# A change to a kernel

A Trainium2 kernel in Tile. Each change is traced through the code before it is run; then its result is given, and at the end why.

## The inputs

From the reference program:

~~~python
D_MODEL = 2048
BATCH = 1
SEQ = 256
DEPTH = 1
CHUNK = 64
D_MIX = D_MODEL
D_MLSTM = D_MIX // 2
MLSTM_HEADS = 4
MLSTM_HEAD_DIM = D_MLSTM // MLSTM_HEADS
D_RGLRU = D_MIX - D_MLSTM
RG_BLOCKS = 8
RG_BLOCK_DIM = D_RGLRU // RG_BLOCKS
CONV_WIDTH = 4
RG_C = 8.0
D_FF = 5632
FFN_WEIGHT = 0.5
ALPHA = float((2 * DEPTH) ** 0.25)
BETA = float((8 * DEPTH) ** -0.25)
LN_EPS = 1e-5
N_SUBLAYERS = 3
IN_COLS = 4 * D_MLSTM + 2 * MLSTM_HEADS + 2 * D_RGLRU
kernel_name = "hybrid_mlstm_rglru_macaron_block"
_drawn_inputs = setup_inputs
def setup_inputs(seed: int = 0) -> dict:
    key = jax.random.key(seed)
    ks = jax.random.split(key, 24)
    nrm = jax.random.normal
    f32 = jnp.float32
    x = nrm(ks[0], (BATCH, SEQ, D_MODEL), f32)
    c = nrm(ks[1], (BATCH, D_MODEL), f32)
    w_ada = nrm(ks[2], (DEPTH, D_MODEL, N_SUBLAYERS * 3 * D_MODEL), f32) * D_MODEL ** -0.5
    b_ada = 0.01 * nrm(ks[3], (DEPTH, N_SUBLAYERS * 3 * D_MODEL), f32)
    ffn1_w13 = nrm(ks[4], (DEPTH, D_MODEL, 2 * D_FF), f32) * D_MODEL ** -0.5
    ffn1_w2 = nrm(ks[5], (DEPTH, D_FF, D_MODEL), f32) * (D_FF ** -0.5 * BETA)
    w_in = nrm(ks[6], (DEPTH, D_MODEL, IN_COLS), f32) * D_MODEL ** -0.5
    f_start = 4 * D_MLSTM + MLSTM_HEADS
    b_in = 0.01 * nrm(ks[7], (DEPTH, IN_COLS), f32)
    b_in = b_in.at[:, f_start:f_start + MLSTM_HEADS].add(
        jnp.linspace(3.0, 6.0, MLSTM_HEADS, dtype=f32))
    mlstm_norm_g = 1.0 + 0.02 * nrm(ks[8], (DEPTH, MLSTM_HEADS, MLSTM_HEAD_DIM), f32)
    rg_conv_w = nrm(ks[9], (DEPTH, CONV_WIDTH, D_RGLRU), f32) * CONV_WIDTH ** -0.5
    rg_conv_b = 0.01 * nrm(ks[10], (DEPTH, D_RGLRU), f32)
    rg_wa = nrm(ks[11], (DEPTH, RG_BLOCKS, RG_BLOCK_DIM, RG_BLOCK_DIM), f32) * RG_BLOCK_DIM ** -0.5
    rg_ba = 0.01 * nrm(ks[12], (DEPTH, D_RGLRU), f32)
    rg_wx = nrm(ks[13], (DEPTH, RG_BLOCKS, RG_BLOCK_DIM, RG_BLOCK_DIM), f32) * RG_BLOCK_DIM ** -0.5
    rg_bx = 0.01 * nrm(ks[14], (DEPTH, D_RGLRU), f32)
    a_pow = jax.random.uniform(ks[15], (DEPTH, D_RGLRU), f32, 0.9, 0.999)
    p = a_pow ** (1.0 / RG_C)
    rg_lambda = jnp.log(p) - jnp.log1p(-p)
    w_out = nrm(ks[16], (DEPTH, D_MIX, D_MODEL), f32) * (D_MIX ** -0.5 * BETA)
    ffn2_w13 = nrm(ks[17], (DEPTH, D_MODEL, 2 * D_FF), f32) * D_MODEL ** -0.5
    ffn2_w2 = nrm(ks[18], (DEPTH, D_FF, D_MODEL), f32) * (D_FF ** -0.5 * BETA)
    ln_g = 1.0 + 0.02 * nrm(ks[19], (DEPTH, N_SUBLAYERS, D_MODEL), f32)
    ln_b = 0.01 * nrm(ks[20], (DEPTH, N_SUBLAYERS, D_MODEL), f32)
    return {"x": x, "c": c, "w_ada": w_ada, "b_ada": b_ada,
            "ffn1_w13": ffn1_w13, "ffn1_w2": ffn1_w2,
            "w_in": w_in, "b_in": b_in, "mlstm_norm_g": mlstm_norm_g,
            "rg_conv_w": rg_conv_w, "rg_conv_b": rg_conv_b,
            "rg_wa": rg_wa, "rg_ba": rg_ba, "rg_wx": rg_wx, "rg_bx": rg_bx,
            "rg_lambda": rg_lambda, "w_out": w_out,
            "ffn2_w13": ffn2_w13, "ffn2_w2": ffn2_w2,
            "ln_g": ln_g, "ln_b": ln_b}
def setup_inputs(seed=0):
    import zlib
    import numpy as np
    out = dict(_drawn_inputs(seed))
    spreads = {}
    factors = {'b_ada': 4.294,
     'mlstm_norm_g': 8.0,
     'rg_conv_b': 8.0,
     'rg_ba': 8.0,
     'rg_bx': 8.0,
     'ln_b': 2.912}
    for name, (base, spread) in spreads.items():
        noise = np.random.default_rng([zlib.crc32(name.encode()), seed]).standard_normal(out[name].shape)
        drawn = base * np.exp(spread * noise) if base else spread * noise
        out[name] = __import__('jax').numpy.asarray(drawn.astype(out[name].dtype))
    for name, factor in factors.items():
        out[name] = (out[name] * factor).astype(out[name].dtype)
    return out
~~~

## The kernel

This version passes the check below. Parts that the changes do not touch are left out, as marked.

~~~python
from contextlib import ExitStack, contextmanager
from itertools import chain
import numpy as np
import concourse.bass as bass
import concourse.tile as tile
from concourse import mybir
from concourse._compat import with_exitstack
from concourse.masks import make_identity
F32 = mybir.dt.float32
F32R = mybir.dt.float32r
AF = mybir.ActivationFunctionType
ALU = mybir.AluOpType
P = 128
D = 2048
S = 256
KT = D // P
NT = S // P
# ... lines 18 to 22 left out
RG_C = 8.0
ALPHA = float(2.0 ** 0.25)
EPS = 1e-5
GRP = 8
STAGES = (3, 4, 4, 5)
RAMP = 24
KEPT = 3
EARLY = ((0, 0), (0, 1), (1, 0), (1, 1))
RAMP_RATE = (1.0, 0.8, 1.0, 0.6)
FFN1_RATE = 0.88
MIX_RATE = 0.5
FFN2_RATE = (0.8, 0.3)
SLOT = 2176
DOUBLE = ()
BY_DMA = ()
class Held:
    def __init__(self, tile):
        self.tile = tile
    def __getitem__(self, key):
        if isinstance(self.tile, list):
            p, t, c = key
            return self.tile[t][p, c]
        return self.tile[key]
@with_exitstack
def block_kernel(ctx: ExitStack, tc: tile.TileContext, a: dict, out: bass.AP):
    nc = tc.nc
    cst = ctx.enter_context(tc.tile_pool(name="cst", bufs=1))
    big = ctx.enter_context(tc.tile_pool(name="big", bufs=1))
    wp = ctx.enter_context(tc.tile_pool(name="wp", bufs=1))
    psp = ctx.enter_context(tc.tile_pool(name="psp", bufs=8, space=bass.MemoryType.PSUM))
    sm = ctx.enter_context(tc.tile_pool(name="sm", bufs=4))
    ph = ctx.enter_context(tc.tile_pool(name="ph", bufs=1))
    def slot(name, dtype=F32):
        return ph.tile([P, SLOT], dtype, tag="slot", bufs=6, name=name)
    def spare():
        return [slot(w, F32R)[:, 0:2048] for w in ("sh", "sl")]
# ... lines 59 to 64 stand in the diff
        if wide[0] and n_raw[0] % 3 == 0:
            return slot(name)[:, 0:D]
        return wp.tile([P, 2048], F32, tag="raw", bufs=4, name=name)
    credit = [0.0, 0.0]
    fine = [False]
    def load(src, name, into=None, raw=None):
        tick()
        raw = raw or raw_tile("r" + name)
        queue().dma_start(raw, src)
        return raw, name, into
    def split(tile, act, low):
        raw, name, into = tile
        hi, lo = into() if into else [wp.tile([P, 2048], F32R, tag=w, bufs=3, name=w[0] + name) for w in ("hi", "lo")]
        step = 512 if fine[0] else 2048
        cols = [slice(c, c + step) for c in range(0, 2048, step)]
        for w in cols:
            act.copy(cut(hi, w), like(raw[:, w], hi))
        for w in cols:
            low.tensor_sub(cut(lo, w), like(raw[:, w], lo), cut(hi, w).bitcast(F32))
        return hi, lo
    def load_w(src, name, into=None):
        return split(load(src, name, into), nc.scalar, nc.vector)
    def cut(t, w):
        return t[:, w] if len(t.shape) == 2 else t[:, w.start // P:w.stop // P, :]
    def like(ap, t):
        return ap if len(t.shape) == 2 else ap.rearrange("p (a b) -> p a b", b=P)
    class Pinned:
        def __init__(self, engine):
            self.engine = engine
            self.last = None
        def __getattr__(self, op):
            def issue(*args, **kw):
                self.last = getattr(self.engine, op)(*args, **kw)
                tc.keep_in_program_order(self.last)
                return self.last
            return issue
    V, A, G, T, Q = (Pinned(e) for e in (nc.vector, nc.scalar, nc.gpsimd, nc.tensor, nc.sync))
    def queue():
        return Q if wide[0] else nc.sync
    @contextmanager
    def behind():
        with ExitStack() as stack:
            for e in (V, A, G):
                stack.enter_context(tc.issue_after(e.last.ins))
            yield
    ident = cst.tile([P, P], F32, name="ident")
    make_identity(nc, ident)
    mhalf = cst.tile([P, 1], F32, name="mhalf")
    nc.gpsimd.memset(mhalf, -0.5)
    def rows_of(ps, col):
        for k in range(4):
            T.matmul(ps[:, k * P:(k + 1) * P], col[:, k:k + 1].to_broadcast([P, P]), ident, start=True, stop=True)
    def idle(ps, n):
        for _ in range(n):
            T.matmul(ps[:, 0:P], ident, ident, start=True, stop=True)
    def row_tile(name):
        return big.tile([P, D], F32, tag="row", bufs=2, name=name)
    scb = row_tile("scb")
    sc = cst.tile([P, KT], F32, name="sc")
    nc.scalar.dma_start(sc, a["c"])
    nc.scalar.activation(sc, sc, AF.Silu)
    c_rows = [bank(f"pc{n}") for n in range(4)]
    idle(c_rows[3], 9)
    for n in range(4):
        rows_of(c_rows[n], sc[:, 4 * n:4 * n + 4])
    def tokens(name):
        return big.tile([P, NT, D], F32, tag="x", name=name)
    x = Held(tokens("x0"))
    u2 = big.tile([P, KT, 2, S], F32R, name="u2")
    uh, ul = u2[:, :, 0, :], u2[:, :, 1, :]
    badac = cst.tile([P, 3, 3, KT], F32, name="badac")
    adac = cst.tile([P, 3, 3, KT], F32, name="adac")
    modc = adac[:, :, 0:2, :]
    gate = Held(row_tile("gate0"))
    dr = ctx.enter_context(tc.tile_pool(name="dr", bufs=1, space=bass.MemoryType.DRAM))
    rowd = dr.tile([KT, P], F32, name="rowd")
    xd = dr.tile([P, NT, D], F32, name="xd")
# ... lines 142 to 148 stand in the diff
            queue().dma_start(raw[:, c], a["w_ada"][i][:, c])
        for n, c in enumerate(cs):
            to = adac[:, s, j, kt:kt + 1] if n == parts - 1 else sc[:, n:n + 1]
            vec.tensor_tensor_reduce(raw[:, c], raw[:, c], scb[:, c], 1.0, base, ALU.mult, ALU.add, to)
            base = to
    def ada_until(s, j, kt):
        while any(key == (s, j, kt) for _, key in todo):
            ada_tile(V if wide[0] else nc.vector)
    def tick():
        credit[0] += credit[1]
        while todo and credit[0] >= 1.0:
            credit[0] -= 1.0
            ada_tile(V if wide[0] else nc.vector)
    def gate_rows(s, weight):
        ps = bank(f"adag{s}")
        nc.tensor.transpose(ps[0:KT, 0:P], adac[:, s, 2, :], ident)
        row = sm.tile([KT, P], F32, tag="grow", bufs=1, name=f"grow{s}")
        nc.scalar.mul(row, ps[0:KT, 0:P], weight)
        nc.gpsimd.dma_start(rowd, row)
        if s == 2:
            gate.tile = row_tile("gate2")
        nc.gpsimd.dma_start(gate[:, :], rowd.rearrange("a b -> (a b)").rearrange("(o n) -> o n", o=1).to_broadcast([P, D]))
    def rstd_of(var, name):
        v = sm.tile([P, 1], F32, tag="ve", name="ve" + name)
        nc.gpsimd.tensor_scalar_add(v, var, EPS)
        r = sm.tile([P, 1], F32, tag="rs", name="rs" + name)
        nc.gpsimd.tensor_tensor(r, v, mhalf, op=ALU.pow)
        return r
    def modulate(s, ns, k0, k, act=nc.scalar, vec=nc.vector, kept=None):
        for kt in range(k0, k0 + k, 2):
            w = min(2, k0 + k - kt)
            ps = bank(f"tu{s}_{kt}")
            for j in range(w):
                for t in range(NT):
                    nc.tensor.transpose(ps[:, j * S + t * P:j * S + (t + 1) * P],
                                        ns[t][:, (kt + j) * P:(kt + j + 1) * P], ident)
            u = sm.tile([P, 2, S], F32, tag="u", bufs=2, name=f"u{s}_{kt}")
            if kept is not None:
                kept.extend(u[:, j, :] for j in range(w))
# ... lines 188 to 192 left out
            end = vec.tensor_sub(ul[:, kt:kt + w, :], u[:, 0:w, :], uh[:, kt:kt + w, :].bitcast(F32))
        return cast, end
    def ln_rows(s):
        gb = []
        for w in ("ln_g", "ln_b"):
            r = raw_tile(f"{w}{s}")
            nc.sync.dma_start(r, a[w][s:s + 1, :].to_broadcast([P, D]))
            gb.append(r)
# ... lines 201 to 209 left out
    def mov_t(ps, hl, acth, actl, k0, t, first, last, pe=nc.tensor, **kw):
        hi, lo = hl
        tk = slice(t * P, (t + 1) * P)
        for j in range(4):
# ... lines 214 to 217 left out
            end = pe.matmul(o, actl[:, k0 + j, tk], cut(hi, w), start=False, stop=last and j == 3, **kw)
        return end
    def mov_u(ps, hl, k, t, first, last, between=lambda: None, both=True):
# ... lines 221 to 228 left out
        if both:
            mov_low(ps, hl, k, t, last)
    def mov_low(ps, hl, k, t, last=False):
        o = like(ps, hl[0])
        for j in range(4):
            w = slice(j * 512, (j + 1) * 512)
            T.matmul(o, ul[:, 4 * k + j, t * P:(t + 1) * P], cut(hl[0], w), start=False, stop=last and j == 3)
    def mov_w(pss, hl, acth, actl, k0, first, last, pe=nc.tensor):
        for t in range(NT):
            end = mov_t(pss[t], hl, acth, actl, k0, t, first, last, pe)
        return end
# ... lines 240 to 243 left out
    def residual(s, t, n, y, sts, add=None):
# ... lines 245 to 247 left out
        (add or (nc.gpsimd if sts else nc.vector)).tensor_add(x[:, t, c], x[:, t, c], g)
# ... lines 249 to 253 left out
    def rstd_in_order(var, nm, sign=1.0):
        v = sm.tile([P, 1], F32, tag="ve", name="ve" + nm)
        G.tensor_scalar(v, var, sign, EPS, op0=ALU.mult, op1=ALU.add)
# ... lines 257 to 259 left out
    def boundary(s, ps, hls, order, mm, sts, following, gated=False):
        cs = [slice(c, c + 512) for c in range(0, D, 512)]
# ... lines 262 to 271 left out
        def products(t):
            for n in order[t]:
                if (t, n) not in ps:
                    ps[t, n] = bank(f"tl{s}{t}{n}")
                end = mm(ps[t, n], t, n)
            return end
        def take(t, n):
            gy = ps[t, n]
            if not gated:
                gy = sm.tile([P, 512], F32, tag="gy", bufs=2, name=f"gy{s}{t}{n}")
                V.tensor_mul(gy, ps[t, n], gate[:, cs[n]])
                yield
            V.tensor_add(x[:, t, cs[n]], x[:, t, cs[n]], gy)
            yield
            V.bn_stats(sts[t][:, n, :], x[:, t, cs[n]])
            yield
        def norm(t, early={}):
            mv = sm.tile([P, 2], F32, tag="mv", name=f"mvp{s}{t}")
            V.bn_aggr(mv, sts[t].rearrange("p a b -> p (a b)"))
# ... lines 291 to 299 left out
            for n, c in enumerate(cs):
                if n in early:
                    continue
                V.scalar_tensor_tensor(x[:, t, c], x[:, t, c], mv[:, 0:1], g[:, c], op0=ALU.subtract, op1=ALU.mult)
                yield
            for n in sorted(range(4), key=lambda n: n in early):
                c = cs[n]
                if following:
                    V.scalar_tensor_tensor(x[:, t, c], x[:, t, c], r, b[:, c], op0=ALU.mult, op1=ALU.add,
                                           accum_out=sq[:, 0, n:n + 1])
                    junk = sm.tile([P, 512], F32, tag="gy" if t else "u", bufs=2, name=f"junk{s}{t}{n}")
                    A.activation(junk, x[:, t, c], AF.Square, bias=sbs, scale=D ** -0.5,
                                 accum_out=sq[:, 1, n:n + 1])
                else:
                    V.scalar_tensor_tensor(x[:, t, c], early.get(n, x[:, t, c]), r, b[:, c], op0=ALU.mult, op1=ALU.add)
                    nc.sync.dma_start(out[t * P:(t + 1) * P, c], x[:, t, c])
                yield
            if following:
                tot = tots[t] = sm.tile([P, 4], F32, tag="tot", bufs=2, name=f"tot{s}{t}")
                V.tensor_reduce(tot[:, 0:2], sq, op=ALU.add, axis=mybir.AxisListType.X)
                V.tensor_scalar(tot[:, 2:3], tot[:, 0:1], 1.0 / D, sb, op0=ALU.mult, op1=ALU.add)
                V.scalar_tensor_tensor(tot[:, 3:4], tot[:, 2:3], tot[:, 2:3], tot[:, 1:2], op0=ALU.mult,
# ... lines 322 to 327 left out
                yield
        def n_of(t, n, k, on_vector):
            m, r, nb = mrb[t]
            if on_vector:
                V.tensor_scalar(n[:, cs[k]], x[:, t, cs[k]], m, r, op0=ALU.add, op1=ALU.mult)
            else:
                A.activation(n[:, cs[k]], x[:, t, cs[k]], AF.Identity, bias=nb, scale=r)
        def turned(t, n, k):
            pt = bank(f"tu{s}{t}_{k}")
# ... lines 337 to 339 left out
        def u_of(t, pt, k, u=None, js=range(4)):
            if u is None:
                u = sm.tile([P, 4, P], F32, tag="u", bufs=2, name=f"u{s}{t}_{k}")
# ... lines 343 to 346 left out
        def u_high(t, u, k, on_vector=False):
            to = uh[:, 4 * k:4 * k + 4, t * P:(t + 1) * P]
            if on_vector:
                V.tensor_copy(to, u)
            else:
                A.copy(to, u)
        def u_low(t, u, k):
            tk = slice(t * P, (t + 1) * P)
            V.tensor_sub(ul[:, 4 * k:4 * k + 4, tk], u, uh[:, 4 * k:4 * k + 4, tk].bitcast(F32))
        def whole_t(ps, raw, u, j, first, last):
            T.matmul(ps, u[:, j, :], raw[:, cs[j]], start=first, stop=last)
        def place(name):
            return [wp.tile([P, 2048], F32R, tag=w, bufs=3, name=w[0] + name) for w in ("hi", "lo")]
        def high(raw, hl, i0=0, i1=4):
            for c in cs[i0:i1]:
                A.copy(cut(hl[0], c), like(raw[:, c], hl[0]))
        def low(raw, hl):
            for c in cs:
                V.tensor_sub(cut(hl[1], c), like(raw[:, c], hl[1]), cut(hl[0], c).bitcast(F32))
        def warm(ps, col):
            T.matmul(ps, col.to_broadcast([P, P]), gate[:, 0:512], start=True, stop=True)
        def takes(t, ns):
            for n in ns:
                yield from take(t, n)
        def run(steps, m=100):
            for _ in range(m):
                if next(steps, steps) is steps:
                    return
        mrb, sums, tots = {}, {}, {}
        if not following:
            early = {n: bank(f"tz{s}{n}") for n in (0, 1)}
            for n in early:
                V.tensor_mul(x[:, 1, cs[n]], x[:, 1, cs[n]], g[:, cs[n]])
        products(0)
        for k in ready:
            fw[k] = split(fw[k], nc.scalar, V)
        run(takes(0, order[0]))
        end = products(1)
        if not following:
            run(norm(0))
            with tc.issue_after(end.ins):
# ... lines 388 to 393 left out
        A.mul(sb, sb, -1.0 / D)
        A.mul(sbs, sb, D ** -0.5)
# ... lines 396 to 410 left out
        n0 = slot(f"n{s}0")[:, 0:D]
        n1 = slot(f"n{s}1")[:, 0:D]
        raws = {k: slot(f"f{nm}{k}")[:, 0:D] for k in fill}
# ... lines 414 to 429 left out
        for j in range(4):
            u_of(0, pt[0], 0, us[0], (j,))
            V.tensor_copy(uh[:, j, 0:P], us[0][:, j, :])
# ... lines 433 to 437 left out
        for k in (1, 2, 3):
            us[k] = u_of(0, pt[k], k, un.get(k))
# ... lines 440 to 459 left out
        for i, (ps, raw, k, j, first, last) in enumerate(whole):
# ... lines 461 to 463 left out
            for n in {turn_at: (0,), turn_at + 1: (1, 3)}.get(i, ()):
                turn(1, n1, n)
            whole_t(ps, raw, un[k], j, first, last)
# ... lines 467 to 501 left out
        nxt.append(([ps0, ps1], nps, more_hl, raws))
    def met(passed, src, nm):
        _, ps, hl, raws = passed
        pss = [ps, bank(f"{nm}b1")]
        alone = [k for k in range(4) if k not in raws]
        for k in range(4):
            if k:
                hl = split((raws[k], f"{nm}b{k}", None), nc.scalar, nc.vector) if k in raws else load_w(src[k], f"{nm}b{k}")
# ... lines 510 to 515 left out
    def ffn(s, w13, w2, start, following):
        yacc = [slot(f"yacc{t}")[:, 0:D] for t in range(NT)]
        groups = [list(range(g, min(g + GRP, NFF))) for g in range(0, NFF, GRP)]
        hts = {}
        to_turn = []
# ... lines 521 to 524 left out
        def new_h(gi):
            hts[gi] = [slot(f"{w}{gi}", F32R)[:, 0:GRP * S].rearrange("p (a b) -> p a b", a=GRP) for w in ("hth", "htl")]
        def rows_block(b):
            i = 8 * (b - b0)
            pg = [bank(f"fg{s}{b}{t}") for t in range(NT)]
            for k in range(4):
                end = mov_w(pg, load_w(w13[i + k], f"fg{s}_{b}{k}"), uh, ul, k * 4, k == 0, k == 3)
                if k in (1, 2):
                    turn_one(end)
            pv = [bank(f"fv{s}{b}{t}") for t in range(NT)]
            for k in range(4):
                mov_w(pv, load_w(w13[i + 4 + k], f"fv{s}_{b}{k}"), uh, ul, k * 4, k == 0, k == 3)
# ... lines 537 to 540 left out
        def swiglu(b, t, g, v):
            sg = sm.tile([P, 512], F32, tag="u", bufs=2, name=f"sg{s}{b}{t}")
            nc.scalar.activation(sg, g, AF.Silu)
            nc.vector.tensor_mul(sg, sg, v)
            to_turn.append((b, t, sg))
        def turn_one(end):
            if not to_turn:
                return
            b, t, sg = to_turn.pop(0)
# ... lines 550 to 553 left out
            with tc.issue_after(end.ins):
# ... lines 555 to 561 left out
        room = [r[:, 512 * i:512 * (i + 1)] for r in (*yacc, gate, x[:, 0, :], x[:, 1, :]) for i in range(4)]
        part = {}
        for b in range(RAMP // 4):
            if b != KEPT:
                for p in range(2):
                    part[b, p] = [room.pop(0) for _ in range(NT)]
        def ramp(ns):
            kept = {}
            n_w = k0 = 0
            made = ()
            ns, turned, spent, rest = ns()
            for st, k in enumerate(STAGES):
                credit[:] = 0.0, RAMP_RATE[st]
                first, last = st == 0, st == len(STAGES) - 1
                if last:
# ... lines 577 to 580 left out
                def tile_of(i):
                    if i not in hls:
                        hls[i] = split(load(a["w13_r"][n_w + i], f"ra{n_w + i}"),
                                       A if first else nc.scalar, V if wide[0] else nc.vector)
                    return hls[i]
                def banks(b, p):
# ... lines 587 to 590 left out
                    return [bank(f"r{'gv'[p]}{st}_{b}{t}") for t in range(NT)]
                def products(b, p, pss, j0, j1, pe=nc.tensor):
                    order = [(t, j) for t in range(NT) for j in range(j0, j1)]
                    for t, j in order if b or p else sorted(order, key=lambda tj: tj[1]):
# ... lines 595 to 599 left out
                        end = j == k - 1 and (last or b != KEPT)
                        pe.matmul(pss[t], uh[:, k0 + j, tk], hi[:, w], start=go, stop=False)
                        pe.matmul(pss[t], uh[:, k0 + j, tk], lo[:, w], start=False, stop=False)
                        mm = pe.matmul(pss[t], ul[:, k0 + j, tk], hi[:, w], start=False, stop=end)
                    return mm
                if first:
                    credit[1] = 0.0
                    ada_tile(V, 2)
                    ada_tile(V, 2)
                    free = slot("ada3")[:, 0:D]
                    raws = [raw_tile("rra0"), slot("rra1")[:, 0:D], free]
# ... lines 611 to 619 left out
                    def cast_u(kt):
                        u = us[kt // 2][:, kt % 2, :]
                        A.copy(uh[:, kt, :], u)
                        V.tensor_sub(ul[:, kt, :], u, uh[:, kt, :].bitcast(F32))
                    def whole(b, p, j):
                        i = 2 * b + p
                        for t in range(NT):
                            end = T.matmul(held[b, p][t], us[j // 2][:, j % 2, t * P:(t + 1) * P],
                                           raws[j][:, i * 512:(i + 1) * 512], start=j == 0, stop=j == k - 1)
                        return end
# ... lines 630 to 638 left out
                    for kt, spot in ((1, free), (2, None)):
                        ada_tile(V, 2)
                        ada_tile(V, 2, spot)
# ... lines 642 to 644 left out
                        for g in EARLY:
                            end = whole(*g, kt)
                    credit[:] = -RAMP_RATE[0], RAMP_RATE[0]
                    wide[0] = True
                    tile_of(3)
                for b in range(RAMP // 4):
                    for p in range(2):
                        if b == RAMP // 4 - 1 and p == (k > 2) and not last:
# ... lines 653 to 657 left out
                            if not first:
                                ahead = split(ahead, nc.scalar, V if wide[0] else nc.vector)
                            ada_until(0, 1, k1 + STAGES[st + 1] - 1)
                            modulate(0, ns, k1, 2, vec=V if wide[0] else nc.vector, kept=unsplit)
                            made = modulate(0, ns, k1 + 2, STAGES[st + 1] - 2, vec=V if wide[0] else nc.vector, kept=unsplit)
                        if (b, p) in held:
                            pss = held[b, p]
                        else:
                            pss = banks(b, p)
                            with ExitStack() as stack:
                                for m in made if b < 2 else ():
                                    stack.enter_context(tc.issue_after(m.ins))
                                if st == 1 and (b, p) == (0, 0):
                                    for j in range(k):
                                        for t in range(NT):
                                            end = nc.tensor.matmul(
                                                pss[t], unsplit[j][:, t * P:(t + 1) * P],
                                                ahead[0][:, j * 512:(j + 1) * 512], start=j == 0, stop=j == k - 1)
                                else:
                                    end = products(b, p, pss, 0, k)
                                for i in range(k if first else 0, 0 if last else min(3 * k, ((2 * b + p + 3) * k + 3) // 4)):
                                    tile_of(i)
                        if b != KEPT:
                            for t in range(NT):
                                if first:
                                    A.copy(part[b, p][t], pss[t])
                                else:
                                    (nc.vector if last else V).tensor_add(part[b, p][t], part[b, p][t], pss[t])
                        if first and b < 2 and p:
                            tile_of(4 + b)
                        turn_one(end)
                    if last and b < 4:
# ... lines 690 to 694 left out
        def g1(gi):
            grp = groups[gi]
            if gi == 2:
# ... lines 698 to 701 left out
                to_make.extend((b, t, part[b, 0][t], part[b, 1][t]) for b in (4, 5) for t in range(NT))
# ... lines 703 to 711 left out
        def g2(gi):
            grp = groups[gi]
            hth, htl = hts[gi]
            nk = len(grp) // 4
            for n in range(4):
                c = slice(n * 512, (n + 1) * 512)
                pss = [bank(f"py{gi}_{n}_{t}") for t in range(NT)]
                for k in range(nk):
                    kg = grp[0] // 4 + k
                    end = mov_w(pss, load_w(w2[kg * 4 + n], f"w2{s}_{kg}_{n}"), hth, htl, k * 4,
                                k == 0, k == nk - 1)
                    if n or k:
                        turn_one(end)
                for t in range(NT):
                    if gi == 0:
                        evac.append(nc.scalar.copy(yacc[t][:, c], pss[t]))
                    else:
                        nc.vector.tensor_add(yacc[t][:, c], yacc[t][:, c], pss[t])
        ps_last = {}
        def g2_kept(gi):
            hth, htl = hts[gi]
            for t in range(NT):
                for n in range(4):
                    ps_last[t, n] = bank(f"tl{s}{t}{n}")
            for n in range(4):
                for k in range(2):
                    hl = load_w(w2[(2 * gi + k) * 4 + n], f"w2{s}_{2 * gi + k}_{n}")
                    for t in range(NT):
                        end = mov_t(ps_last[t, n], hl, hth, htl, k * 4, t, k == 0, False)
                    if n or k:
                        turn_one(end)
        ramp(start)
        credit[:] = 0.0, FFN1_RATE
        g2(0)
        for gi in range(2, len(groups)):
            g1(gi)
            if gi == len(groups) - 2:
                ada_until(s, 2, KT - 1)
# ... lines 750 to 755 stand in the diff
                if gi == len(groups) - 2:
                    for t in range(NT):
                        for n in range(4):
                            residual(s, t, n, yacc[t][:, n * 512:(n + 1) * 512], None)
        ada_until(s + 1, 1, KT - 1)
        hth, htl = hts[len(groups) - 1]
        credit[:] = 0.0, 0.0
        fine[0] = True
        hls = [load_w(w2[(NFF // 4 - 1) * 4 + n], f"w2{s}l{n}", (spare, half(0), half(1), None)[n]) for n in range(4)]
        boundary(s, ps_last, hls, ((0, 1, 2, 3), (3, 0, 1, 2)),
# ... lines 766 to 772 stand in the diff
            sg = sm.tile([P, 512], F32, tag="u", bufs=2, name=f"sg{s}{b}{t}")
            nc.scalar.activation(sg, g, AF.Silu)
            nc.vector.tensor_mul(sg, sg, v)
            to_turn.append((b, t, sg))
        def turn_one(end):
            if not to_turn:
                return
            b, t, sg = to_turn.pop(0)
            if b not in hts:
                h = slot(f"ht{b}", F32R)[:, 0:2048].rearrange("p (w a b) -> p w a b", w=2, a=4)
                hts[b] = h[:, 0], h[:, 1]
            hth, htl = hts[b]
            tk = slice(t * P, (t + 1) * P)
            ps = bank(f"th{b}{t}")
            with tc.issue_after(end.ins):
                for j in range(4):
                    nc.tensor.transpose(ps[:, j * P:(j + 1) * P], sg[:, j * P:(j + 1) * P], ident)
            ps = ps.rearrange("p (a b) -> p a b", a=4)
            nc.scalar.copy(hth[:, :, tk], ps)
            nc.vector.tensor_sub(htl[:, :, tk], ps, hth[:, :, tk].bitcast(F32))
        def rows_block(b, passed=None):
            i = 8 * b
            if passed:
                pg, pv = passed[0], met(passed, w13[4:8], f"fv{s}")
            else:
                pg = [bank(f"fg{s}{b}{t}") for t in range(NT)]
                for k in range(4):
                    end = mov_w(pg, load_w(w13[i + k], f"fg{s}_{b}{k}"), uh, ul, k * 4, k == 0, k == 3)
                    if k in (1, 2):
                        turn_one(end)
                pv = [bank(f"fv{s}{b}{t}") for t in range(NT)]
                for k in range(4):
                    mov_w(pv, load_w(w13[i + 4 + k], f"fv{s}_{b}{k}"), uh, ul, k * 4, k == 0, k == 3)
            for t in range(NT):
                swiglu(b, t, pg[t], pv[t])
        def sums(q, to):
            f = raw_tile(f"sums{q}").rearrange("p (a b) -> p a b", b=P)
            for t in range(NT):
                tk, k = slice(t * P, (t + 1) * P), slice(8 * q, 8 * q + 8)
                nc.vector.tensor_add(f[:, 8 * t:8 * t + 8, :], uh[:, k, tk].bitcast(F32), ul[:, k, tk].bitcast(F32))
            a11, a12, a21, a22 = (f[:, 4 * i:4 * i + 4, :] for i in range(4))
            nc.vector.tensor_sub(a22, a21, a22)
            nc.vector.tensor_sub(a21, a21, a11)
            nc.vector.tensor_sub(a11, a22, a11)
            nc.vector.tensor_add(a12, a12, a11)
            hi, lo = to()
            nc.scalar.copy(hi, f)
            nc.vector.tensor_sub(lo, f, hi.bitcast(F32))
            return hi, lo
        def in_x():
            both = big.tile([P, 2, KT, P], F32R, tag="x", name="ws0")
            return both[:, 0], both[:, 1]
        def in_slot():
            return [t.rearrange("p (a b) -> p a b", b=P) for t in (
                slot("ws1", F32R)[:, 0:2048], big.tile([P, D], F32R, tag="row", bufs=2, name="ws1l"))]
        def yx_tile(kgs, n, k, pss, first, last):
# ... lines 829 to 834 stand in the diff
                    yield yx_tile(kgs, n, k, pss, not k, k == 1)
                c = slice(n * 512, (n + 1) * 512)
                for t in range(NT):
                    if kgs[0] == 0:
                        nc.scalar.copy(yacc[t][:, c], pss[t])
                    else:
                        nc.vector.tensor_add(yacc[t][:, c], yacc[t][:, c], pss[t])
        def fast_block(b, ws, xs, plan):
            i = 8 * b
            quads = len(ws)
            dma = b in BY_DMA
            W, vec = {}, nc.vector
            f, ps = {}, {}
            done = {}
            def part(bk, hl, h, k0, t, first, last, again=False):
                return mov_t(bk, hl, *h, k0, t, first, last, T, skip_group_check=again)
            def fresh(q, k, row=False):
                n = f"fw{s}_{b}{2 * q + k}"
                return load(w13[i + 2 * q + k], n, None, row_tile(n) if row else None)
            def halves(tile, w=""):
                return split((tile[0], tile[1] + w, None), nc.scalar, nc.vector)
            def seen(key, tag, bk, q):
                if q == 0:
                    f[key] = sm.tile([P, 512], F32, tag=tag, bufs=2, name=f"f{key}{s}{b}")
                    nc.scalar.copy(f[key], bk)
                else:
                    vec.tensor_add(f[key], f[key], bk)
            def at(key):
# ... lines 863 to 871 stand in the diff
            u = uh, ul
            vs = []
            for w in plan:
                q = done.get(w, 0)
                done[w] = q + 1
                ku = 8 * q
                if w == "P1":
                    W["a", q] = fresh(q, 0, q == 0)
                    if q:
                        del ps["1"]
                    end = part(at("1"), halves(W["a", q]), u, ku, 0, True, True)
                    seen("1", "u", at("1"), q)
                elif w == "P5":
                    W["c", q] = fresh(q, 4, not DOUBLE and 4 <= b < n_b - 1)
                    a, c = W["a", q], W["c", q]
                    vec.tensor_sub(a[0], c[0], a[0])
                    hl = halves(a, "p")
                    if dma:
                        nc.gpsimd.dma_start(c[0], w13[i + 2 * q + 5], accum_op=ALU.add)
                    normal("5", hl, ws[q], 12, 0)
                    if q == quads - 1:
# ... lines 893 to 898 stand in the diff
                    if dma:
                        nc.gpsimd.dma_start(a[0], w13[i + 2 * q + 1], accum_op=ALU.add)
# ... lines 901 to 906 stand in the diff
                        normal("3", halves(d), ws[q], 4, 0)
                        if q:
# ... lines 909 to 915 stand in the diff
                    seen("3", "u", at("1"), q)
                    if q:
                        vec.tensor_add(f["5"], f["5"], f["3"])
                elif w == "P2":
# ... lines 920 to 925 stand in the diff
                elif w == "G":
                    hl = load_w(w13[i + 2 + q], f"fw{s}_{b}{2 + q}")
                    for t in range(NT):
                        normal("24"[t], hl, u, 8 + 4 * q, t)
                elif w == "V":
                    vs = [load_w(w13[i + 6 + k], f"fw{s}_{b}{6 + k}") for k in range(2)]
# ... lines 932 to 953 stand in the diff
        nc.gpsimd.dma_start(xd, x.tile)
        rows_block(1)
        credit[1] = FFN2_RATE[1]
# ... lines 957 to 965 stand in the diff
                    ws.append(sums(1, in_slot))
            if b in DOUBLE:
                fast_block(b, ws, x_tiles(kgs, (0, 1, 2)), D6)
                fast_block(b + 1, ws[:1], x_tiles(kgs, (3,)), S2)
            else:
                fast_block(b, ws[:1], x_tiles(kgs, (0, 1)), S4)
                fast_block(b + 1, ws[:1], x_tiles(kgs, (2, 3)), S4)
        gate_rows(s, 0.5)
        for t in range(NT):
            for n in range(4):
                c = slice(n * 512, (n + 1) * 512)
                nc.vector.tensor_mul(yacc[t][:, c], yacc[t][:, c], gate[:, c])
            nc.gpsimd.dma_start(yacc[t], xd[:, t, :], accum_op=ALU.add)
        x.tile = yacc
        pss, hls = {}, {}
        kgs = tuple(range(n_b - 3, n_b))
        def begun():
            pss[0] = [bank(f"tl{s}{t}0") for t in range(NT)]
            for k in range(2):
                yield yx_tile(kgs, 0, k, pss[0], not k, False)
        fast_block(n_b - 1, ws[:1], begun(), S2)
        def gated(k, into=None):
            tile = load(w2[kgs[k] * 4 + 3], f"w2{s}l{k}", into)
            for c in range(0, D, 512):
                nc.vector.tensor_mul(tile[0][:, c:c + 512], tile[0][:, c:c + 512], gate[:, 1536:])
            hls[k] = split(tile, nc.scalar, nc.vector)
        for i, (n, k) in enumerate(((1, 0), (1, 1), (0, 2), (1, 2), (2, 0), (2, 1), (2, 2))):
            if not k:
                pss[n] = [bank(f"tl{s}{t}{n}") for t in range(NT)]
            end = mov_w(pss[n], load_w(w2[kgs[k] * 4 + n], f"w2{s}_{kgs[k]}_{n}"), *hts[kgs[k]], 0, not k, k == 2)
            turn_one(end)
            if i in (0, 3):
                gated(1 + i // 3, half(i // 3))
            if k == 2:
                for t in range(NT):
                    residual(s, t, n, pss[n][t], sts, nc.vector)
        fine[0] = True
        gated(0)
        def last(ps, t, n):
            for i in range(3):
                end = mov_t(ps, hls[i], *hts[kgs[i]], 0, t, i == 0, i == 2)
            return end
        boundary(s, {}, hls, ((3,), (3,)), last, sts, None, True)
    def log1p_exp_neg(dst, src, z, q):
# ... lines 1010 to 1016 left out
        for k in (15, 13, 11, 9, 7, 5, 3):
            nc.vector.scalar_tensor_tensor(dst, dst, 1.0 / k, q, op0=ALU.add, op1=ALU.mult)
        nc.vector.scalar_tensor_tensor(dst, dst, 1.0, z, op0=ALU.add, op1=ALU.mult)
# ... lines 1020 to 1031 left out
    def mixer(following):
# ... lines 1033 to 1039 left out
        def proj(i0, n, dst, after=None):
# ... lines 1041 to 1051 left out
        for n in range(2):
            c = slice(n * 512, (n + 1) * 512)
            w = [a["w_vo"][8 + n * 4 + k] for k in range(4)]
            if n == 0:
                passed = nxt.pop()
                pss = passed[0]
                credit[:] = -2.0, MIX_RATE
                og = slot("og")[:, 0:2048].rearrange("p (t d) -> p t d", t=NT)
# ... lines 1060 to 1068 left out
        ggt = slot("gg")
# ... lines 1070 to 1078 left out
        misc = slot("misc")
# ... lines 1080 to 1086 left out
        def gates():
# ... lines 1088 to 1093 left out
            nc.vector.tensor_tensor_scan(fc, ones, lf, 0.0, op0=ALU.mult, op1=ALU.add)
# ... lines 1095 to 1105 left out
        xrt = slot("xr")
        xr = xrt[:, 0:8 * (S + 3)].rearrange("p (a b) -> p a b", a=8)
        xc, ii, rr, gg = v8(slot("xc")), v8(slot("ii")), v8(xrt), v8(ggt)
        hr = xc
        def conv():
            for n in range(8):
                nc.vector.tensor_scalar(xc[:, n, :], xr[:, n, 0:S], rgp[:, 0, n:n + 1], rgp[:, 4, n:n + 1],
                                        op0=ALU.mult, op1=ALU.add)
                for tap in range(1, CW):
                    nc.vector.scalar_tensor_tensor(xc[:, n, :], xr[:, n, tap:tap + S], rgp[:, tap, n:n + 1],
                                                   xc[:, n, :], op0=ALU.mult, op1=ALU.add)
        def rg_gates():
            wax = raw_tile("wax").rearrange("p (a b) -> p a b", a=16)
# ... lines 1119 to 1125 left out
        def recurrence():
            for n in range(0, 8, 2):
# ... lines 1128 to 1134 left out
                nc.vector.scalar_tensor_tensor(xc[:, b, :], sq, 1.0, xc[:, b, :], op0=ALU.add, op1=ALU.mult)
# ... lines 1136 to 1138 left out
            nc.vector.tensor_tensor_scan(hr.rearrange("p a b -> p (a b)"), rr.rearrange("p a b -> p (a b)"),
                                         ii.rearrange("p a b -> p (a b)"), 0.0, op0=ALU.mult, op1=ALU.add)
        def rg_out():
            for n in range(0, 8, 2):
# ... lines 1143 to 1145 left out
                nc.vector.tensor_scalar(t2, t2, 0.044715, 1.0, op0=ALU.mult, op1=ALU.add)
                nc.vector.tensor_mul(t2, t2, gg[:, b, :])
                nc.scalar.activation(t2, t2, AF.Tanh, scale=float(np.sqrt(2.0 / np.pi)))
                nc.vector.scalar_tensor_tensor(t2, t2, 1.0, gg[:, b, :], op0=ALU.add, op1=ALU.mult)
# ... lines 1150 to 1158 left out
        rh, rl = v8(slot("rh", F32R)), v8(slot("rl", F32R))
# ... lines 1160 to 1162 left out
        v = slot("v")[:, 0:NT * H * (DH + 1)].rearrange("p (t h d) -> p t h d", t=NT, h=H)
# ... lines 1164 to 1174 left out
        kt_ = v8(slot("k"))
        proj(17, 8, kt_)
        gate_cols()
        def head(h, qt_):
# ... lines 1179 to 1181 left out
            nc.vector.scalar_tensor_tensor(dw[:, 0:S], pm[:, :S], gcol[:, h:h + 1], msk,
                                           op0=ALU.add, op1=ALU.min)
            nc.vector.scalar_tensor_tensor(dw[:, S:S + P], pm[:, P:S], gcol[:, 4 + h:5 + h], msk[:, 0:P],
                                           op0=ALU.add, op1=ALU.min)
# ... lines 1186 to 1227 left out
        pss = {}
        def out_tile(n, k, first, last):
# ... lines 1230 to 1232 left out
            mov_w(pss[n], load_w(a["w_out"][k * 4 + n], f"wo{n}{k}"), ah, al, k % 2 * 4, first, last)
            if last:
# ... lines 1235 to 1258 left out
        credit[:] = 0.0, 0.0
        for i, k in enumerate((2, 3, 0, 1)):
# ... lines 1261 to 1263 left out
        hls = {k: load_w(a["w_out"][k * 4 + 3], f"wo3{k}", {1: rows(8), 3: spare}.get(k)) for k in order[0]}
        def last(ps, t, n):
            for i, k in enumerate(order[t]):
                ah, al = (uh, ul) if k < 2 else (rh, rl)
                mov_t(ps, hls[k], ah, al, k % 2 * 4, t, i == 0, i == 3)
        boundary(s, {}, hls, ((3,), (3,)), last, sts, following)
    def start():
        for t in range(NT):
            for c in range(0, D, 1024):
                nc.sync.dma_start(x[:, t, c:c + 1024], a["x"][t * P:(t + 1) * P, c:c + 1024])
        nc.scalar.dma_start(badac.rearrange("p a b c -> p (a b c)"), a["b_ada"])
        n0 = [slot(f"n0{t}")[:, 0:D] for t in range(NT)]
# ... lines 1276 to 1283 left out
        for t in range(NT):
            st = sm.tile([P, 4, 6], F32, tag="st", name=f"stx{t}")
            for n in range(4):
                V.bn_stats(st[:, n, :], x[:, t, n * 512:(n + 1) * 512])
            mv = sm.tile([P, 2], F32, tag="mv", name=f"mvx{t}")
            V.bn_aggr(mv, st.rearrange("p a b -> p (a b)"))
            r = rstd_of(mv[:, 1:2], f"x{t}")
            nb = sm.tile([P, 1], F32, tag="nb", name=f"nbx{t}")
            if t == 0:
                V.tensor_scalar_add(badac[:, :, 1, :], badac[:, :, 1, :], 1.0)
# ... lines 1294 to 1297 left out
            mom.append((r, nb))
# ... lines 1299 to 1305 left out
        def rest():
            c = slice(STAGES[0] * P, D)
# ... lines 1308 to 1330 left out
def _layout(x, c, w_ada, b_ada, ffn1_w13, ffn1_w2, w_in, b_in, mlstm_norm_g, rg_conv_w, rg_conv_b, rg_wa, rg_ba,
# ... lines 1332 to 1335 left out
    w = w_ada[0].reshape(D, 3, 3, KT, P).transpose(1, 2, 3, 4, 0)
    o["w_ada"] = np.stack([w[t] for t in _ada_tiles()])
    o["b_ada"] = _chan(b_ada[0])
    for i, (w13, w2) in enumerate(((ffn1_w13, ffn1_w2), (ffn2_w13, ffn2_w2)), 1):
# ... lines 1340 to 1345 left out
    for k in STAGES:
# ... lines 1347 to 1349 left out
        tiles.append(t.reshape(P, -1, 2048).transpose(1, 0, 2))
# ... lines 1351 to 1353 left out
    wif = np.zeros((D, P), w.dtype)
# ... lines 1355 to 1374 left out
def kernel(**inputs):
# ... lines 1376 to 1381 left out
    o = nc.dram_tensor("out_dram", (S, D), F32, kind="ExternalOutput").ap()
# ... lines 1383 to 1385 left out
    return np.asarray(r.results[0]["out_dram"]).reshape(1, S, D)
~~~

## The check

Each version is built for the chip and then run in the instruction-level simulator with its race detector on. The run must end, and the outputs must be finite and agree with the reference within bounds. A version can fail by a data race, a semaphore race, a deadlock, NaN or inf, wrong values, a read of memory that it has not written, or a refusal by the build. The simulator fills memory that was never written with NaN and refuses most reads of bytes that still belong to an earlier tile. Tile gives a tile its slot at its first write; tiles of one tag take their slots in the order in which the code first writes them, while other ready work may be reordered; a deadlock over slots is found when the kernel is built.

## Change 1, to the kernel above

~~~diff
--- before.py
+++ after.py
@@ -59,6 +59,7 @@
     def bank(name):
         return psp.tile([P, 512], F32, tag="ps", name=name)
     wide = [False]
+    extra = [False]
     n_raw = [1]
     def raw_tile(name):
         n_raw[0] += wide[0]
@@ -142,7 +143,8 @@
     todo = list(enumerate(_ada_tiles()))
     def ada_tile(vec=nc.vector, parts=1, raw=None):
         i, (s, j, kt) = todo.pop(0)
-        raw = raw_tile(f"ada{i}") if raw is None else raw
+        if raw is None:
+            raw = slot(f"ada{i}")[:, 0:D] if extra[0] else raw_tile(f"ada{i}")
         base = badac[:, s, j, kt:kt + 1]
         cs = [slice(n * D // parts, (n + 1) * D // parts) for n in range(parts)]
         for c in cs:
@@ -750,6 +752,7 @@
                 gate_rows(s, 0.5)
                 credit[0] -= 2.0
             if gi == len(groups) - 1:
+                credit[:] = 0.0, 0.0
                 g2_kept(gi - 1)
             else:
                 g2(gi - 1)
@@ -766,7 +769,7 @@
                  lambda ps, t, n: mov_t(ps, hls[n], hth, htl, 0, t, False, True), sts, following)
     def last_ffn(s, w13, w2):
         n_b = NFF // 4
-        yacc = [slot(f"yacc{t}")[:, 0:D] for t in range(NT)]
+        yacc = []
         sts = new_stats(s)
         hts, to_turn = {}, []
         def swiglu(b, t, g, v):
@@ -829,6 +832,8 @@
             hth, htl = hts[kgs[k]]
             return mov_w(pss, load_w(w2[kgs[k] * 4 + n], f"w2{s}_{kgs[k]}_{n}"), hth, htl, 0, first, last, T)
         def x_tiles(kgs, ns):
+            if not yacc:
+                yacc.extend(slot(f"yacc{t}")[:, 0:D] for t in range(NT))
             for n in ns:
                 pss = [bank(f"py{kgs[0]}_{n}_{t}") for t in range(NT)]
                 for k in range(2):
@@ -863,9 +868,9 @@
                 if key not in ps:
                     ps[key] = bank(f"f{key}{b}")
                 return ps[key]
-            n_at, count = {}, {}
+            n_at, made = {}, set()
             single = quads == 1
-            uses = {"2": quads + 2 * single, "4": quads + 2 * single, "5": quads, "3": quads}
+            uses = {"2": quads + 2 * single, "4": quads + 2 * single, "5": quads, "3": quads, "P3": quads, "P7": quads}
             def normal(key, hl, h, k0, t):
                 n_at[key] = n_at.get(key, 0) + 1
                 return part(at(key), hl, h, k0, t, n_at[key] == 1, n_at[key] == uses[key])
@@ -893,6 +898,7 @@
                         f["5"] = sm.tile([P, 512], F32, tag="gy", bufs=2, name=f"f5{s}{b}")
                         nc.scalar.copy(f["5"], at("5"))
                 elif w == "P6":
+                    a = W["a", q]
                     d = W["d", q] = fresh(q, 5, q == 1)
                     vec.scalar_tensor_tensor(a[0], a[0], -1.0, d[0], op0=ALU.mult, op1=ALU.subtract)
                     hl = halves(a, "q")
@@ -901,6 +907,7 @@
                     part(at("1"), hl, ws[q], 0, 0, False, True, True)
                     seen("2", "gy", at("1"), q)
                 elif w == "P3":
+                    d = W["d", q]
                     if single:
                         part(at("5"), halves(d), ws[q], 4, 0, False, False, True)
                     else:
@@ -909,7 +916,7 @@
                             vec.tensor_add(f["2"], f["2"], f["5"])
                             vec.tensor_add(f["2"], f["2"], at("3"))
                 elif w == "P7":
-                    c = W["c", q]
+                    c, d = W["c", q], W["d", q]
                     if not dma:
                         vec.tensor_add(c[0], c[0], d[0])
                     part(at("1"), halves(c, "q"), ws[q], 8, 0, False, True, True)
@@ -920,6 +927,7 @@
                     W["b", q] = fresh(q, 1)
                     normal("2", halves(W["b", q]), u, ku + 4, 0)
                 elif w == "P4":
+                    a = W["a", q]
                     if not dma:
                         vec.tensor_add(a[0], a[0], W["b", q][0])
                     normal("4", halves(a, "r"), u, ku + 4, 1)
@@ -932,22 +940,23 @@
                     for t in range(NT):
                         for k in range(2):
                             part(at("51"[t]), vs[k], u, 8 + 4 * k, t, False, k == 1, True)
-                    vec.tensor_add(f["2"], f["2"], at("5"))
-                    vec.tensor_add(f["5"], f["5"], at("1"))
                 elif w == "X":
                     end = next(xs)
                 elif w == "t":
                     turn_one(end)
-                for key, to in (("2", "1"), ("4", "3")):
-                    if n_at.get(key) == uses[key] and key not in count and to in f and done.get("P7", 0) == quads:
-                        count[key] = 1
-                        vec.tensor_add(f[to], f[to], at(key))
-                        nc.scalar.activation(f[to], f[to], AF.Silu)
-            for _ in xs:
-                assert False
-            for t, (h, v) in enumerate((("1", "2"), ("3", "5"))):
-                vec.tensor_mul(f[h], f[h], f[v])
-                to_turn.append((b, t, f[h]))
+                if single and w == "V":
+                    vec.tensor_add(f["2"], f["2"], at("5"))
+                    vec.tensor_add(f["5"], f["5"], at("1"))
+                for t, (key, g, v, last) in enumerate((("2", "1", "2", "P3"), ("4", "3", "5", "P7"))):
+                    if key not in made and n_at.get(key) == uses[key] and done.get(("P1", "P7")[t]) == quads:
+                        made.add(key)
+                        vec.tensor_add(f[g], f[g], at(key))
+                        nc.scalar.activation(f[g], f[g], AF.Silu)
+                    if key in made and v not in made and done.get("V" if single else last) == uses[last]:
+                        made.add(v)
+                        vec.tensor_mul(f[g], f[g], f[v])
+                        to_turn.append((b, t, f[g]))
+        extra[0] = True
         credit[:] = 0.0, FFN2_RATE[0]
         rows_block(0, nxt.pop())
         scale_x()
@@ -957,9 +966,11 @@
         ws = [sums(0, in_x)]
         S4 = "P1 t X t P5 X P6 P3 X P7 P2 G P4 G X V".split()
         S2 = "P1 t G t P5 X P6 P3 G P7 P2 X P4 V".split()
-        D6 = "P1 t X t P5 X P6 P3 X P7 P2 P4 P1 X P5 X P6 P3 X P7 P2 P4".split()
+        D6 = "P1 t X t P5 X P6 P3 X P7 P1 P2 X P5 P4 X P6 P3 P2 X P7 P4".split()
         for b in range(2, n_b - 1, 2):
             kgs = (b - 2, b - 1)
+            if b == 2:
+                extra[0] = False
             if b == 4:
                 ada_until(s, 2, KT - 1)
                 if DOUBLE:
~~~

### Trace

1. The hunks in order:
- a new flag `extra`, with no memory of its own;
- `ada_tile` takes its raw tile from tag `slot` (6 bufs) while `extra[0]` is true, otherwise from `raw_tile`;
- `ffn` zeroes `credit` before the last `g2_kept`;
- `last_ffn` makes `yacc` an empty list, filled in `x_tiles`;
- `n_at, made` replaces `n_at, count`, and `uses` gains "P3" and "P7";
- P6, P3, P7 and P4 re-read `a`, `d`, `c` from `W`;
- the V adds move below the branch chain, the closing multiplies move into the per-step loop, and `for _ in xs: assert False` goes;
- `extra[0]` is set before `rows_block(0, ...)` and cleared at `b == 2`;
- the plan D6 is reordered.

2. Which plans run? `DOUBLE = ()`, so `if b in DOUBLE` is never taken. Every `fast_block` receives `ws[:1]`, hence `quads = 1` and `single` is true. D6 is dead code here. `BY_DMA = ()` makes `dma` false. `uses` is 2:3, 4:3, 5:1, 3:1, P3:1, P7:1.

3. Are the re-read names bound before use? In S4 the order is P1, P5, P6, P3, P7, P2, P4. P1 writes `W["a", 0]`, P5 writes `W["c", 0]`, P6 writes `W["d", 0]`, P2 writes `W["b", 0]`. P6 and P4 read "a", P3 reads "d", P7 reads "c" and "d". Each key exists by then and q stays 0, so the objects are the same ones that the old locals named. S2 keeps the same order for these. This closes.

4. Does the new `made` loop fire at the right step? In S4, `n_at["2"]` counts P2 as 1, the first G as 2 and the second G as 3. `n_at["4"]` counts first G 1, P4 2, second G 3. After the second G, P1 and P7 are both done, so f["1"] takes bank "2", f["3"] takes bank "4", and both get Silu.
At V the two adds into f["2"] and f["5"] are issued first, then `done.get("V") == uses["P3"]`, 1 == 1, and both multiplies follow with one `to_turn` entry each. In S2, "2" reaches 3 at P2 and "4" at P4, after P7 in both cases, and V is last. Each f tile is written by its `seen` or copy (P1, P6, P7, P5) before these reads. The operands are SBUF with at most one PSUM tensor per VectorE instruction, as the Trainium skill's PSUM page requires. This closes.

5. Could the late `yacc` change who holds a slot? `slot(...)` only names a tile, and the slot is given at first write, which is the scalar copy in the first X group of b = 2. The call now sits inside the generator body, so it runs at the first `next(xs)`. `yacc.extend` mutates the closed-over list, and the later `x.tile = yacc` is a list, which `Held.__getitem__` handles. At b = 2 the long-lived slots are ht0, ht1 and two yacc, with ht2 and ht3 to come: six. `ws[0]` lies in tag "x", and `in_slot` is not reached.

6. Does `extra` starve the tag? The ada tiles are written by a DMA and read by one `tensor_tensor_reduce`, after which the slot is free. They occur only between the start of `last_ffn` work and b = 2. The mixer-boundary slots are read by earlier-issued work. The body of `boundary` is partly left out, so the exact count cannot be formed; no cycle shows in the printed lines. Zeroing `credit` in `ffn` only defers tiles to later `tick` or `ada_until` calls, which still pop them in order.

7. What did the removed `for _ in xs` do besides assert? The generator reads:
`for n in ns:` banks, then `for k in range(2):` `yield yx_tile(kgs, n, k, pss, not k, k == 1)`, and only after that loop `nc.scalar.copy(yacc[t][:, c], pss[t])` for `kgs[0] == 0`, or `tensor_add` otherwise. The evacuation of a given n therefore runs only when the generator is resumed after that n's second yield.

8. By hand for b = 2: `x_tiles((0, 1), (0, 1))` yields four times, and S4 has four X words.
- X1 returns n=0, k=0.
- X2 returns n=0, k=1.
- X3 resumes, copies bank pair n=0 into `yacc[t][:, 0:512]`, then returns n=1, k=0.
- X4 returns n=1, k=1, and the generator is suspended there.
The copy into `yacc[t][:, 512:1024]` needs a fifth resume. The old `for _ in xs` supplied it: the loop resumed the body, the copies were issued, StopIteration ended it and the assert never ran. No fifth `next` remains. A suspended generator that is dropped is closed, and does not run its remaining statements.

9. Does anything else write those columns? For b = 3 the generator is `x_tiles((0, 1), (2, 3))`: n=2 is copied at X3, n=3 (columns 1536:2048) is never copied. The middle trips b = 4 and b = 6, with `kgs = (2, 3)` and `kgs = (4, 5)`, add n=0 and blocks 5 and 7 add n=2; the adds for n=1 and n=3 are lost in the same way. The last pair, b = 8 and 9 with `kgs = (6, 7)`, does the same. With n_b = 44 / 4 = 11, the final `fast_block(10, ..., begun(), S2)` has two X and two yields with nothing after them, so it loses nothing, but it writes only banks.

10. First read of the missing columns: after the loop, `nc.vector.tensor_mul(yacc[t][:, c], yacc[t][:, c], gate[:, c])` runs for n = 0..3. For n = 1 it reads columns 512:1024 of a tile whose only writes were 0:512 and 1024:1536. That slot was used earlier by other tiles of tag `slot` (all of ffn1 and the mixer cycled through the six), so the bytes still belong to an earlier tile. The read is refused before any value reaches the output. Columns 1536:2048 meet the same at n = 3.

11. Do the abandoned banks hang the build? The n=1 banks have matmuls as their only accessors, so their release depends on those writes alone, and the eight PSUM slots keep turning. Nothing waits for the missing copies, since Tile draws no dependencies on copies that were never traced.

12. Weighing: names, counts, gating and late slot assignment close. The removed drain loop is certain on every schedule: half of each `yacc` tile is never written, and the gate multiply reads it. The forecast is a refused read of bytes not written by that tile, ahead of any comparison of values.

Verdict before the run: it reads memory that it has not written, or goes out of bounds (chance of passing: 3 in 100).

### Result

The version read memory that it had not written, or went out of bounds.

~~~text
RuntimeError: Attempt to read data for sbuf tensor ht2_9373 (id: 1079) accessed memory that's potentially conflicting with
  - ada134_8822 (line 56, id: 1007)
~~~

## Trying a fix

The message says that a read of `ht2` met bytes still owned by `ada134`, an earlier tile of tag `slot`. In `fast_block`, `made` holds two kinds of mark. For t = 0 the tuple has key "2" and v "2", so `made.add(key)` makes `v not in made` false for good. The multiply and `to_turn.append` for t = 0 never happen; t = 1, with "4" and "5", works. Block 2 thus turns only columns 128:256 of `ht2`, and block 4's X reads 0:128 too. The condition on `v` set this off; step 4 missed it. Marking by `last` ("P3" or "P7") separates the marks for every plan. The removed drain of `xs` is a second fault, found in steps 7 to 10 and masked here: its evacuation of the last n must be resumed.

~~~diff
--- before.py
+++ after.py
@@ -953,8 +953,10 @@
                         vec.tensor_add(f[g], f[g], at(key))
                         nc.scalar.activation(f[g], f[g], AF.Silu)
-                    if key in made and v not in made and done.get("V" if single else last) == uses[last]:
-                        made.add(v)
+                    if key in made and last not in made and done.get("V" if single else last) == uses[last]:
+                        made.add(last)
                         vec.tensor_mul(f[g], f[g], f[v])
                         to_turn.append((b, t, f[g]))
+            for _ in xs:
+                assert False
         extra[0] = True
         credit[:] = 0.0, FFN2_RATE[0]
~~~

At V both token tiles now reach the multiply, in order t = 0, t = 1, so the next block's two t words write all of `ht2` and its successors. The resumed generator copies or adds n = 1 and n = 3, filling both `yacc` tiles; four X words meet four yields, so the assert stays silent. The steady count is six slots: two `yacc`, four ht. The main risk is slot order around the partly printed boundary, now with the added writers. Chance of passing: 86 in 100.

The patched version passed the check.

The patch cures both faults; neither mend was tested alone, nor was the version run on a chip. It gives up the removal of the drain. "Block 2 thus turns": block 3's t words turn `ht2`. "its successors" is false for `ht10`, which the tail's `turn_one(end)` turns. "four X words" is false for block 10, with two and two yields. "four ht": `ht3` is first written in block 4, after the last reads of `ht0` and `ht1`.

## Why change 1 failed

The check's rule decides: most reads of bytes that still belong to an earlier tile are refused, and this one is. Before the change the multiplies ran once per t after the plan loop, with no guard. The second fault's rule: code after a generator's last yield runs only on a resume, which `for _ in xs` gave. A chip would be harmed (not run): the second projection would multiply stale bytes and drop the t = 0 half of every `fast_block`.

The trace in hindsight. The outcome was right, by a wrong cause. The forecast rested on steps 7 to 10, the undrained generator.

Step 4 is false: "both multiplies follow with one `to_turn` entry each". At V only t = 1 gets a multiply and an entry. Step 12 is false in the same place, where it counts gating among what closes. Step 5 counts `ht3` beside `ht0` and `ht1`, whose last reads come in block 3, before `ht3` is first written in block 4: three ht tiles at most, not four.

The fault of steps 7 to 10 is real by the code, but comes later: its first bad read is the gate multiply after the block loop, while `ht2` is read at b = 4. The patched version resumes the generator, so its pass does not show what that fault does by itself.

Steps 6 and 11 rested partly on left-out lines or a guess. The result settles that the build finished; it does not test the `yacc` read.

To carry over. When one set guards two once-only actions, put the actual keys of each iteration into it by hand and check that no mark of one action or iteration equals that of another. When a drain loop after a generator is removed, check what ran after its last yield.
